# A change to a kernel

A Trainium2 kernel in Tile. Each change is traced through the code before it is run; then its result is given, and at the end why.

## The inputs

From the reference program:

~~~python
D_MODEL = 1024
BATCH = 1
SEQ = 128
DEPTH = 1
DEC_BATCH = 1
DEC_SEQ = 512
PAST_LEN = 128
F32 = jnp.float32
GRID_W = 64
POS_BASE = 10000.0
EPS = 1e-6
N_DIR = 2
D_MIX = D_MODEL
N_MIXERS = 4
GROUP_W = D_MIX // N_MIXERS
D_FF = -(-8 * D_MODEL // (3 * 256)) * 256
HY_W = GROUP_W
HY_IN = 3 * HY_W
HY_SHORT = 3
HY_BANDS = 16
HY_EMB = 1 + 2 * HY_BANDS
HY_HIDDEN = 64
HY_DECAY_TARGET = 1e-2
HY_FAST = 0.3
HY_SLOW = 1.5
SSD_HEADDIM = 64
SSD_INNER = GROUP_W
SSD_HEADS = SSD_INNER // SSD_HEADDIM
SSD_GROUPS = 2
SSD_STATE = 64
SSD_CONV = 4
SSD_CHUNK = 64
SSD_XBC = SSD_INNER + 2 * SSD_GROUPS * SSD_STATE
SSD_IN = SSD_INNER + SSD_XBC + N_DIR * SSD_HEADS
LRU_W = GROUP_W
LRU_HEADS = 4
LRU_HD = LRU_W // LRU_HEADS
LRU_CONV = 4
LRU_C = 8.0
LRU_IN = 2 * LRU_W
GDN_HEAD_DIM = 64
GDN_HEADS = GROUP_W // GDN_HEAD_DIM
GDN_CONV = 4
GDN_CHUNK = 64
GDN_IN = 4 * GROUP_W + 2 * N_DIR * GDN_HEADS
IN_W = HY_IN + SSD_IN + LRU_IN + GDN_IN
_first_inputs = setup_inputs
~~~

## The kernel

This version passes the check below. Parts that the changes do not touch are left out, as marked.

~~~python
import math
from contextlib import ExitStack
import numpy as np
import concourse.bass as bass
import concourse.bacc as bacc
import concourse.tile as tile
from concourse import mybir
from concourse.bass_utils import run_bass_kernel_spmd
F32 = mybir.dt.float32
F32R = mybir.dt.float32r
AF = mybir.ActivationFunctionType
ALU = mybir.AluOpType
AX = mybir.AxisListType
PSUM = bass.MemoryType.PSUM
DRAM = bass.MemoryType.DRAM
P = 128
D = 1024
KT = 8
NLAT = 512
NCTX = 128
NT = 5
NTOK = 640
FF = 2816
FT = FF // P
EPS = 1e-6
XW = 645
CW = 642
# ... lines 28 to 31 left out
RAWB = 4
PRI = {'start': -944, 'mod00': 2696, 'hyk11': 1265, 'mod0b': 2465, 'ln1': 1628, 'mod01': 2955, 'ln1a': 167, 'mod02': -718, 'ln1b': 103, 'pcb': 223, 'ln1c': 1485, 'hyk10': 417, 'psj': 1862, 'zs0': 2044, 'zm0': -455, 'zs1': 881, 'zm1': 8, 'zs2': -414, 'zm2': 393, 'ze': 1399, 'dt': 933, 'g_k0': 2123, 'g_k1': 2629, 'g_kch': 972, 'lru_x0': 1527, 'hyk1b': 1451, 'lru_x1': 1575, 'hyk20': 544, 'hyk21': 1740, 'hyk22': 1814, 'hyk23': 1707, 'hyk24': 1990, 'g_kc2': 276, 'g_q0': 2384, 'lru_m': 2899, 'lru_k': 1498, 'g_q1': 5036, 'lru_m0': 406, 'lru_m1': 2421, 'g_0': 4095, 'g_N1': 163, 'g_A1': 1465, 'lru_g0': 2433, 'lru_f1': 3633, 'lru_g1': 2240, 'g_N3': 705, 'g_A3': 334, 'lru_f0': 1412, 'g_N2': 541, 'g_A2': 635, 'g_v0': 548, 'g_v1': 2397, 'g_N0': 172, 'g_A0': 2820, 'lru_h0': 2965, 'lru_h1': 2619, 'g_N4': 593, 'g_A4': 618, 'ssd_i0': 2774, 'lru_q': 2553, 'lru_e0': 1709, 'ssd_i1': 2822, 'lru_e1': 2530, 'g_vt': 1745, 'lru_s': 2094, 'g_nq': 2189, 'ssd_i3': 2918, 'ssd_i2': 2870, 'gz1': 3762, 'hy_v0': 1937, 'gz0': 2627, 'hy_10': 4373, 'mod20': 2831, 'g_base': -389, 'hy_v1': 2055, 'hy_11': 2440, 'mod21': 1302, 'g_mg': 2913, 'hy_00': 2567, 'mod22': 2350, 'hy_01': 2595, 'mod23': 1837, 'g_m4': 1148, 'g_m03': 1303, 'g_m12': 2034, 'g_scan': 3264, 'ssd_0': 3102, 'g_u40': 2369, 'g_u41': 2320, 'g_u00': 1882, 'g_u01': 2336, 'g_u30': 557, 'g_u31': 2358, 'g_u10': 2369, 'g_u11': 2380, 'g_u20': 1806, 'g_u21': 2402, 'g_s40': 4492, 'g_s41': 2958, 'mod40': 2376, 'ssd_p4': 5380, 'mod41': 2698, 'g_s00': 601, 'g_s31': 2981, 'ssd_p0': 3161, 'g_s10': 2343, 'g_s21': 2586, 'mod42': 2634, 'g_o4': 2441, 'g_f4': 2509, 'ssd_p3': 3197, 'mod30': 1471, 'ssd_p1': 3326, 'g_s20': 2566, 'g_s11': 3455, 'mod43': 307, 'g_o1': 2401, 'g_f1': 1956, 'g_s30': 2992, 'ssd_p2': 2893, 'g_s01': 3006, 'g_o3': -46, 'g_f3': 2760, 'mod31': 4255, 'ssd_e': 4063, 'g_o2': 2169, 'g_f2': 883, 'g_o0': 697, 'g_f0': 1847, 'po_lru': 2438, 'po_lru1': 2582, 'mod32': 2201, 'mod33': 1666, 'po_lru0': 1699, 'po_gdn': 5099, 'po_gdn1': 5500, 'mod50': 2718, 'po_gdn0': 4149, 'po_ssd': 3645, 'mod51': 556, 'po_ssd1': 4259, 'po_ssd0': 4824, 'hy_c': 4288, 'hy_t': 3649, 'hy_f4': 2554, 'mod52': 89, 'hy_f3': 2521, 'hy_f1': 2545, 'hy_f2': 2488, 'hy_f0': 2124, 'hy_y1': 664, 'hy_y0': 4124, 'gam': 412, 'po_x4': 1254, 'po_x1': 4228, 'po_x2': 4233, 'po_x0': 3441, 'po_x3': 3747, 'po_s': 2293, 'out04': 482, 'out01': 2542, 'out02': 9821, 'out00': 8067, 'out03': 6014, 'out14': 2981, 'out11': 4232, 'out12': 6019, 'out10': 3671, 'out13': 5720, 'ln2': 3582, 'mod53': -782, 'ffn': 2467}
RG = {'px': 1, 'pplru': 1, 'ppgdn': 1, 'pkv': 1, 'psz': 1}
PRLOG = []
ROWS = {}
NRA = 10
_r = 0
for _n, _c in (("c", 1), ("c_ctx", 1), ("g_mix", 1), ("g_ffn", 1), ("b_mod", 6),
               ("hy_conv", 3), ("gdn_conv", 4), ("ssd_conv", 4), ("lru_conv", 4), ("lru_b_r", 2), ("lru_b_i", 2),
               ("lru_lambda", 2), ("ssd_norm", 1), ("state_lru", 2), ("gdn_norm", 1)):
    ROWS[_n] = _r
    _r += _c
NROW = _r
def c642(t):
    return t * P if t < 4 else NLAT + 2
def make_consts():
# ... lines 48 to 82 left out
    def parts(x):
        hi = (x.view(np.uint32) & np.uint32(0xffffe000)).view(f32)
        return hi, x - hi
# ... lines 86 to 94 left out
    for j, m in enumerate((np.eye(P), le, le.T, cc, sc, np.ones((P, P)))):
# ... lines 96 to 122 left out
    out["k_m16"] = m16
    return out
def body(nc, tc, I, O, dbg=()):
    ctx = ExitStack()
    with ctx:
        _body(ctx, nc, tc, I, O, dbg)
def _body(ctx, nc, tc, I, O, dbg):
    V, S, G, PE, SY = nc.vector, nc.scalar, nc.gpsimd, nc.tensor, nc.sync
    def PR(name):
        if name in PRI:
            tc.cur_priority = PRI[name]
        PRLOG.append((name, tc.cur_priority))
    def dump(name, ap):
        if name in dbg:
# ... lines 137 to 145 stand in the diff
    pa = ctx.enter_context(tc.tile_pool(name="pa", bufs=5, space=PSUM))
    def psi(name):
        return pip.tile([P, 512], F32, tag="ip", name=name)
    def ps(name):
        return pa.tile([P, 512], F32, tag="a", name=name)
    def ring(k, dflt):
        return (psi, ps)[RG.get(k, dflt)]
    PR("start")
    ident = cp.tile([P, P], F32, name="ident")
    pack = cp.tile([P, 5, P], F32, tag="pack", name="pack")
    cols = cp.tile([P, 5], F32, name="cols")
    m16 = cp.tile([P, 2, 32], F32, name="m16")
    mskr = cp.tile([P, 3, P], F32R, name="mskr")
    colv = cp.tile([P, KT, NROW], F32, name="colv")
    R = ROWS
    NRB = NROW - NRA
    utri, ltri, ccx, scx, ones = (pack[:, j, :] for j in range(5))
# ... lines 163 to 166 left out
    wst = ctx.enter_context(tc.tile_pool(name="wst", bufs=2))
    cvp = ctx.enter_context(tc.tile_pool(name="cvp", bufs=1))
    mix_s = ctx.enter_context(ExitStack())
    mixp = mix_s.enter_context(tc.tile_pool(name="mixp", bufs=1))
# ... lines 171 to 192 left out
    ft = kp.tile([33, NTOK], F32, tag="ft", name="ft")
    w1 = kp.tile([33, 64], F32, name="w1")
    w2 = kp.tile([64, 64], F32, name="w2")
    rws = [(rowa[R[nm]:R[nm] + ap.shape[0], :ap.shape[1]], ap) for nm, ap in (
# ... lines 197 to 199 left out
    with tc.high_priority(offset=9000):
        for dst, src in (xl[0], (posc, I["k_posc"]), (oh, I["k_oh"]), (posr, I["k_posr"]), xl[1], rws[0], rws[1], (ident, I["k_pack"][:, 0]),
                         xl[2], *rws[2:], xl[3], xl[4]):
            SY.dma_start(dst, src)
        st = [("raw", RAWB), ("hi", 2), ("raw", RAWB), ("lo", 2)]
# ... lines 205 to 208 left out
    for c0, nm in ((0, "hy_b1"), (1, "hy_b2")):
        G.dma_start(hyc[:, c0:c0 + 1], I[nm].rearrange("o k -> k o"))
    G.dma_start(hyc[:, 2:4], I["hy_freq"][0].rearrange("j k -> k j"))
    G.dma_start(w2, I["hy_w2"][0])
    mh = cp.tile([P, 1], F32, name="mh")
    V.memset(mh, -0.5)
    last_pow = [None]
    def rpow(ap):
        m = mh[:, :]
        for _ in range(len(ap.shape) - 2):
            m = m[:, None]
        last_pow[0] = G.tensor_tensor(ap, ap, m.to_broadcast(list(ap.shape)), op=ALU.pow)
    def rstd_(dst, ss, n, eps=EPS):
        V.tensor_scalar(dst, ss, 1.0 / n, eps, op0=ALU.mult, op1=ALU.add)
        rpow(dst)
    xs_dram = dp.tile([P, NT, D], F32, name="xs_dram")
    ss5 = cp.tile([P, NT], F32, name="ss5")
# ... lines 226 to 228 left out
    for t in range(NT):
# ... lines 230 to 235 left out
        S.activation(sqj, xt[:, t, :], AF.Square, accum_out=ss5[:, t:t + 1])
    with tc.issue_after(last_pos.ins):
        pca = ps("pca")
        for b in range(KT):
            PE.transpose(pca[:, b * NRA:(b + 1) * NRA], rowa[:, b * P:(b + 1) * P], ident[:NRA, :NRA])
        V.tensor_copy(colv[:, :, 0:NRA], pca[:, :KT * NRA].rearrange("p (b r) -> p b r", b=KT))
    sc2 = cp.tile([P, KT, 32], F32, name="sc2")
    V.memset(sc2, 0.0)
    S.activation(sc2[:, :, 0:2], colv[:, :, R["c"]:R["c"] + 2], AF.Silu)
    modc = cp.tile([P, 2, KT, 2], F32, name="modc")
    gb = cp.tile([P, 2, KT], F32, name="gb")
    for j_, (nm, i_) in enumerate((("g_mix", 1), ("g_ffn", 4))):
        V.scalar_tensor_tensor(gb[:, j_], colv[:, :, R["b_mod"] + i_], 1.0, colv[:, :, R[nm]], op0=ALU.add, op1=ALU.mult)
    rstd_(ss5, ss5, D)
    with tc.issue_after(last_pow[0].ins):
        def ldrow(name, ap, w):
            n = ap.shape[0]
            r = R[name] - NRA
# ... lines 254 to 261 left out
        ldrow("ssd_norm", I["ssd_norm"], 256)
        ldrow("state_lru", I["state_lru"][0, 0], 256)
        G.dma_start(m16, I["k_m16"])
        g4 = I["gdn_norm"][:, None, :].to_broadcast([1, 4, 64])
        r_ = R["gdn_norm"] - NRA
        G.dma_start(rowb[r_:r_ + 1, :256].rearrange("p (h d) -> p h d", h=4), g4)
    tt(dg, ident[:, None].to_broadcast([P, NT, P]), ss5[:, :, None].to_broadcast([P, NT, P]), ALU.mult)
    def sin_layer(src, w, j0, name, pool=psi):
        out = kp.tile([64, NTOK], F32, tag=name, name=name)
        nn = kp.tile([64, NTOK], F32, tag="h1n", name=name + "n")
        for j in range(2):
            pm = pool(f"{name}{j}")
            PE.matmul(pm[:64, :320], w, src[:, j * 320:(j + 1) * 320], start=True, stop=True)
            V.tensor_scalar(out[:, j * 320:(j + 1) * 320], pm[:64, :320], hyc[:, j0:j0 + 1], hyc[:, 2 + j0:3 + j0], op0=ALU.add, op1=ALU.mult)
        V.tensor_scalar(nn, out, 1.0 / (2 * math.pi), MAGIC, op0=ALU.mult, op1=ALU.add)
        V.tensor_scalar(nn, nn, MAGIC, None, op0=ALU.subtract)
# ... lines 278 to 283 left out
        S.activation(out, out, AF.Sin)
        return out
    gs_m = cp.tile([P, KT, 2], F32, name="gs_m")
    gs_f = cp.tile([P, KT, 2], F32, name="gs_f")
# ... lines 288 to 294 left out
    def mod_part(i, c0, w, wms):
        nk = KT // len(wms)
        nm_ = f"{i}_{c0}"
        pm = ring("mod", 0)(f"pm{nm_}")
# ... lines 299 to 302 left out
        S.copy(mr[:, :w], pm[:, :w])
        pmt = ring("modt", 0)(f"pmt{nm_}")
        n = w // P
        ks = slice(c0 // P, c0 // P + n)
        if i in (2, 5):
            SY.dma_start(mr[2:3, :w], I["b_mod"][:, i * D + c0:i * D + c0 + w])
            PE.matmul(pmt[:2, :w], sel2, mr[:, :w], start=True, stop=True)
            S.copy(mr[:2, :w], pmt[:2, :w])
# ... lines 311 to 314 left out
        src = pmt[:, 0:2 * n].rearrange("p (k g) -> p k g", k=n)
        if i in MSLOT:
            tt(modc[:, MSLOT[i], ks], src, colv[:, ks, R["b_mod"] + i:R["b_mod"] + i + 1].to_broadcast([P, n, 2]), ALU.add)
        else:
            dst, nm, j = (gs_m, "g_mix", 0) if i == 1 else (gs_f, "g_ffn", 1)
            tt(dst[:, ks], src, colv[:, ks, R[nm]:R[nm] + 1].to_broadcast([P, n, 2]), ALU.mult)
            tt(dst[:, ks], dst[:, ks], gb[:, j, ks, None].to_broadcast([P, n, 2]), ALU.add)
# ... lines 322 to 326 left out
    hhi = mp.tile([P, KT, NTOK], F32R, tag="hhi", name="hhi")
    hlo = mp.tile([P, KT, NTOK], F32R, tag="hlo", name="hlo")
    def ln_T(x_t, dg, gsc, sh, pool, tag, hhi, hlo, kts):
        for kt in kts:
# ... lines 331 to 334 left out
            hf = pool.tile([P, NTOK], F32, tag=tag, bufs=2, name=f"hf{kt}")
            S.activation(hf[:, :512], pt0, AF.Identity, bias=sh[:, kt, 0:1], scale=gsc[:, kt, 0:1])
            V.tensor_scalar(hf[:, 512:], pt1[:, (kt % 4) * P:(kt % 4 + 1) * P], gsc[:, kt, 1:2], sh[:, kt, 1:2], op0=ALU.mult, op1=ALU.add)
            last_ev[0] = S.copy(hhi[:, kt], hf)
            last_ev[1] = V.tensor_tensor(hlo[:, kt], hf, hhi[:, kt].bitcast(F32), op=ALU.subtract)
# ... lines 340 to 346 left out
    def pcb_f():
        pcb_ = ps("pcb")
        for b in range(KT):
            PE.transpose(pcb_[:, b * NRB:(b + 1) * NRB], rowb[:, b * P:(b + 1) * P], ident[32:32 + NRB, 32:32 + NRB])
        V.tensor_copy(colv[:, :, NRA:], pcb_[:, :KT * NRB].rearrange("p (b r) -> p b r", b=KT))
        for r0, n in ((R["gdn_conv"], 8), (R["gdn_norm"], 1)):
            V.tensor_scalar(colv[:, :, r0:r0 + n], colv[:, :, r0:r0 + n], 0.5, None, op0=ALU.mult)
# ... lines 354 to 370 left out
    after(last_mt[0], lambda: (PR("pcb"), pcb_f(), PR("ln1c"), lnk(range(4, KT))))
# ... lines 372 to 377 left out
    rsA = mixp.tile([P, CW], F32, tag="CT", name="rsA")
    rsB = mixp.tile([P, CW], F32, tag="BT", name="rsB")
# ... lines 380 to 388 left out
    lds = [lambda: zload(0),
# ... lines 390 to 392 left out
           lambda: [(bc[:, c0:c0 + 8], I[nm].rearrange("o d h -> o (d h)").to_broadcast([P, 8]))
                    for c0, nm in ((0, "ssd_dt_bias"), (8, "gdn_dt_bias"), (24, "ssd_a_log"), (32, "gdn_a_log"))],
           lambda: [(pack, I["k_pack"][:, 1:])]]
    last_z = last_dma[0]
    with tc.high_priority(offset=9000):
        for f in lds:
            for dst, src in f():
                with tc.issue_after(last_z.ins):
                    last_z = SY.dma_start(dst, src)
# ... lines 402 to 407 left out
    def load_w(src, name, shape3):
        with tc.high_priority(offset=HPW):
            return load_w_(src, name, shape3)
    def load_w_(src, name, shape3, spare=False):
        raw = wst.tile([P, 1024], F32, tag="raw", bufs=RAWB, name="r_" + name)
        hi, lo = (wst.tile([P, 1024], F32R, tag="raw" if spare else tg, bufs=RAWB if spare else 2, name=tg[0] + "_" + name) for tg in ("hi", "lo"))
        a, b = shape3
        f = lambda t: t[:, :a * b].rearrange("p (a b) -> p a b", a=a)
        SY.dma_start(f(raw), src)
        split(raw[:, :a * b], hi[:, :a * b], lo[:, :a * b])
        return f(hi), f(lo)
    def inproj(col0, name):
        wh, wl = load_w(w_in[:, col0:col0 + P].rearrange("(k p) c -> p k c", p=P), name, (KT, P))
        out = []
        for j in range(2):
            pj = pip.tile([P, 512], F32, tag="ip", name=f"ip_{name}_{j}")
            c = slice(j * 320, (j + 1) * 320)
# ... lines 425 to 446 left out
            V.scalar_tensor_tensor(out, th, 1.0, out, op0=ALU.add, op1=ALU.mult)
            G.memset(xpd[:, 514:516], 0.0)
    def conv_(pj, wrow, blk, ntap, out):
        xpd = xpads[cnt[0] % 2]
        cnt[0] += 1
        S.copy(xpd[:, 2:322], pj[0][:, :320])
        S.copy(xpd[:, 322:514], pj[1][:, :192])
        S.copy(xpd[:, 516:644], pj[1][:, 192:320])
        left = ntap // 2
        w = lambda j: colv[:, blk, R[wrow] + j:R[wrow] + j + 1]
        S.mul(out, xpd[:, 2 - left:2 - left + CW], w(0))
        for j in range(1, ntap):
            o = 2 - left + j
            V.scalar_tensor_tensor(out, xpd[:, o:o + CW], w(j), out, op0=ALU.mult, op1=ALU.add)
# ... lines 461 to 466 stand in the diff
    grd = dp.tile([32, 2, NT, P], F32, name="grd")
    def log1p_(dst, e, w, l, r):
        V.tensor_scalar(w, e, 1.0, None, op0=ALU.add)
        S.activation(l, w, AF.Ln)
        V.reciprocal(r, w)
        V.tensor_scalar(w, w, -1.0, None, op0=ALU.add)
        tt(w, e, w, ALU.subtract)
        tt(w, w, r, ALU.mult)
        tt(dst, l, w, ALU.add)
    qk_s = ctx.enter_context(ExitStack())
    qkp = qk_s.enter_context(tc.tile_pool(name="qkp", bufs=1))
    gk = ExitStack()
    gkp = gk.enter_context(tc.tile_pool(name="gkp", bufs=1))
    PR("psj")
    xr_ = rv3(rsB, 0, NT, 24)
    zt = mixp.tile([P, 1280], F32, tag="zt", name="zt").rearrange("p (t c) -> p t c", t=NT)
    pzz = [(psi if t < 3 else ps)(f"pzz{t}") for t in range(NT)]
    for q, (k0, nk) in enumerate(ZK):
        PR(f"zs{q}")
        if True:
            hi, lo = (wst.tile([P, 1024], F32R, tag=tg, bufs=nb, name=f"{tg}_z{q}")
                      for tg, nb in ((("hi", 2), ("lo", 2)) if q < 2 else (("raw", RAWB),) * 2))
            rv = zraw[q]
            hv, lv = (a[:, :nk * 280].rearrange("p (k c) -> p k c", k=nk) for a in (hi, lo))
            for src, c in ((rv, slice(0, 256)), (wsm[:, k0:k0 + nk], slice(256, 280))):
                S.copy(hv[:, :, c], src)
                tt(lv[:, :, c], src, hv[:, :, c].bitcast(F32), ALU.subtract)
# ... lines 494 to 501 left out
    for t in range(NT):
        tt(xr_[:, t], pzz[t][:, 256:280], bc[:, 0:24], ALU.add)
        S.activation(zt[:, t], pzz[t][:, :256], AF.Silu)
# ... lines 505 to 509 left out
    knT = gkp.tile([P, 2, NTOK], F32, name="knT")
# ... lines 511 to 515 left out
    def norms(dst2, r, name):
        pnm = ring(name, 0)(name)
        for i in range(2):
            sq = cvp.tile([P, CW], F32, tag="tmp", bufs=1, name=f"{name}{i}")
            S.activation(sq, dst2[i], AF.Square)
            for t in range(NT):
                PE.matmul(pnm[:, t * 4 + i * 2:t * 4 + i * 2 + 2], sq[:, cs_(t)], blk2, start=True, stop=True)
        V.tensor_scalar(r, pnm[:, :20].rearrange("p (t c) -> p t c", t=NT), EPS, None, op0=ALU.add)
        rpow(r)
# ... lines 525 to 534 left out
    xc = [mixp.tile([P, CW], F32, tag=("BT", "CT")[i], name=f"xc{i}") for i in range(2)]
# ... lines 536 to 538 left out
    def lru_g(i):
# ... lines 540 to 542 left out
        S.copy(gt[i][:, 0:320], pj[0][:, :320])
        S.copy(gt[i][:, 320:512], pj[1][:, :192])
        S.copy(gt[i][:, 514:642], pj[1][:, 192:320])
    xsT = {}
    bct = {}
    def ssd_in(blk):
        PR(f"ssd_i{blk}")
        if blk < 2:
            dst = xsT[blk] = mixp.tile([P, CW], F32, tag=f"xsT{blk}", name=f"xsT{blk}")
        else:
            nm = ("BT", "CT")[blk - 2]
            dst = bct[nm] = mixp.tile([P, CW], F32, tag=nm, name=nm)
# ... lines 555 to 565 left out
    S.activation(ee, ee, AF.Exp, scale=-1.0)
    log1p_(sp, ee, ww, ln, rw)
    lnw = rv3(rsA, 248, NT, 16).rearrange("p t (m e) -> p t m e", m=2)
    V.scalar_tensor_tensor(lnw[:, :, 1], xr_[:, :, 16:24], 0.0, sp[:, :, 16:24], op0=ALU.min, op1=ALU.subtract)
    V.scalar_tensor_tensor(sp, xr_, 0.0, sp, op0=ALU.max, op1=ALU.add)
# ... lines 571 to 573 left out
    tt(ac, sp[:, :, 0:16], nea[:, None, :].to_broadcast([P, NT, 16]), ALU.mult)
    acf = ac.rearrange("p t c -> p (t c)")
    ptot = ps("ptot")
    PE.matmul(ptot[:, :80], ones, acf, start=True, stop=True)
# ... lines 578 to 585 left out
    tt(grw[:, :, 1], lflat, gflat, ALU.subtract)
# ... lines 587 to 594 left out
    for t in range(NT):
        PE.transpose(pgr[t // 4][:32, (t % 4) * P:(t % 4 + 1) * P], grw[:, t].rearrange("p a c -> p (a c)"), ident)
    for pg_, t0, n in ((pgr[0], 0, 4), (pgr[1], 4, 1)):
        src = pg_[:32, :n * P].rearrange("p (t c) -> p t c", t=n)
        S.copy(gh[:, t0:t0 + n], src)
        tt(gl[:, t0:t0 + n], src, gh[:, t0:t0 + n].bitcast(F32), ALU.subtract)
# ... lines 601 to 603 left out
    def decay_setup(LT, RT, m):
        V.memset(LT.bitcast(F32), 1.0)
        G.memset(RT.bitcast(F32), 0.0)
        for d in range(2):
            r0 = 16 + m * 8 + d * 4
            G.dma_start(LT[32 * d:32 * d + 8], grd[r0:r0 + 4].rearrange("h a t c -> (h a) t c"))
            G.dma_start(RT[32 * d:32 * d + 8], I["k_rt"][:, None].to_broadcast([8, 2, 4, P]))
    cnt_d = [0]
    def decay_rows(RT, m, t):
        b = cnt_d[0] % 2
        cnt_d[0] += 1
        for d in range(2):
            G.dma_start(RT[32 * d + 8:32 * d + 10, b], grd[m * 8 + d * 4:m * 8 + d * 4 + 4, :, t].rearrange("h a c -> a h c"))
        return b
    def decay_T(out, LT, RT, b, t, name, d, pool=ps):
        r = slice(32 * d, 32 * d + 10)
        pe_ = pool(f"{name}{d}")
        PE.matmul(pe_, LT[r, t], RT[r, b].rearrange("p h c -> p (h c)"), start=True, stop=False)
        PE.matmul(pe_, mskr[:, 0], mskr[:, None, 1 + d].to_broadcast([P, 4, P]), start=False, stop=True)
        S.activation(out.rearrange("p h c -> p (h c)"), pe_, AF.Exp)
    mixed = {}
    def cs_(t):
        return slice(c642(t), c642(t) + P)
    def hf2(b):
        return slice(b * 64, b * 64 + 64)
# ... lines 629 to 632 left out
    def mixdump(nm):
        for i in range(2):
            if "d_mix_" + nm in dbg:
                SY.dma_start(O["d_mix_" + nm].rearrange("p (i t) -> p i t", i=2)[:, i], mixed[nm][i])
# ... lines 637 to 732 left out
        for t0, n in ((0, 4), (4, 1)):
# ... lines 734 to 744 left out
    for gi, nm in enumerate(("lru_w_r", "lru_w_i")):
# ... lines 746 to 761 left out
        S.activation(l1, l1, AF.Exp, scale=-1.0)
# ... lines 763 to 765 left out
    V.tensor_scalar(kan, kap, 4.0, None, op0=ALU.mult)
# ... lines 767 to 787 left out
        V.tensor_scalar(g2_, g2_, 0.044715, 1.0, op0=ALU.mult, op1=ALU.add)
        tt(g2_, g2_, gt[i], ALU.mult)
        last_th[0] = S.activation(g2_, g2_, AF.Tanh, scale=math.sqrt(2.0 / math.pi))
        V.scalar_tensor_tensor(gt[i], g2_, 1.0, gt[i], op0=ALU.add, op1=ALU.mult)
# ... lines 792 to 848 left out
    def EN(t):
        rb = decay_rows(gRT, 1, t)
        pkk, pkq = {}, {}
        for d in range(2):
            PR(f"g_N{t}")
            E = Eh[cnt_e[0] % 3]
# ... lines 855 to 883 left out
    def gate_proj(blk):
        PR(f"gz{blk}")
        pj = inproj(2824 + blk * P, f"gz{blk}")
        for j in range(2):
            zv = zgT[:, blk, j * 320:(j + 1) * 320]
# ... lines 889 to 894 left out
    V.tensor_scalar(rq, rq, 0.125, None, op0=ALU.mult)
# ... lines 896 to 969 left out
    bl = lambda b: slice(b * 32, b * 32 + 32)
# ... lines 971 to 973 left out
    def g_merge(tg, ts_):
        PR(f"g_m{tg}")
        tl = list(range(NT))[ts_]
# ... lines 977 to 982 left out
        for d in range(2):
            for q in range(4):
                (V, G)[d].tensor_tensor(BD[d][bl(q), :nt, :, bl(q)], Nm[bl(q), ts_, d, :, bl(q)], m16[bl(q), d][:, None, None, :].to_broadcast([32, nt, 4, 32]), op=ALU.mult)
        for d, k, t, h, c in its:
            PE.matmul(pg[:, c:c + 32], BD[d][:, k, h], T1v[:, d, t, h], start=True, stop=True)
        for d in range(2):
            for q in range(4):
                S.copy(BD[d][bl(q), :nt, :, bl(q)], vw(pg[bl(q), d * nt * P:(d + 1) * nt * P]))
# ... lines 991 to 993 left out
        for d in range(2):
            cd = slice(d * nt * P, (d + 1) * nt * P)
            tt(U0v[:, d, ts_], U0v[:, d, ts_], vw(pu[:, cd]), ALU.subtract)
            for t in tl:
                V.transpose(T1v[:, d, t], U0v[:, d, t])
            for q in range(4):
                S.copy(U[bl(q), ts_, d, :, bl(q)], U0v[bl(q), d, ts_])
            for b in (2 * d, 2 * d + 1):
                o = (b - 2 * d) * 32
                S.copy(T64[bl(b), ts_, :, o:o + 32], T1v[bl(b), d, ts_])
        for d in range(2):
# ... lines 1005 to 1009 left out
            cd = slice(d * nt * P, (d + 1) * nt * P)
            for f, s in pairs[d]:
                S.copy(Gc[d][bl(s), ts_], vw(pg[bl(s), cd]))
# ... lines 1013 to 1019 left out
            for f, s in pairs[d]:
                S.mul(U[bl(f), ts_, d, :, bl(s)], vw(pu[bl(f), cd]), -1.0)
            f, s = pairs[d][d]
            o = f * 32 - d * 64
            S.mul(T64[bl(s), ts_, :, o:o + 32], vw(pt_[bl(s), cd]), -1.0)
        for d in range(2):
            f, s = d, 1 - d
            for k, t in enumerate(tl):
                for h in range(4):
                    c = (k * 4 + h) * 64
                    PE.matmul(pg[hf2(s), c:c + 64], Nm[hf2(f), t, d, h, hf2(s)], T64[hf2(f), t, h, :], start=True, stop=True)
            S.copy(G2[hf2(s), :nt], vw(pg[hf2(s), :nt * 256]))
            for k, t in enumerate(tl):
                for h in range(4):
                    c = (k * 4 + h) * 64
                    PE.matmul(pu[hf2(f), c:c + 64], G2[hf2(s), k, h, :], U[hf2(s), t, d, h, hf2(s)], start=True, stop=True)
            S.mul(U[hf2(f), ts_, d, :, hf2(s)], vw(pu[hf2(f), :nt * 256]), -1.0)
    mod_q(2, 1)
    gate_proj(1)
    g_merge("4", slice(4, 5))
# ... lines 1040 to 1044 left out
    g_merge("03", slice(0, 4, 3))
    g_merge("12", slice(1, 3))
# ... lines 1047 to 1054 left out
    for hh in range(2):
        V.tensor_copy(egb[hf2(hh)], etot[hf2(hh), :, 1, :, hh::2])
# ... lines 1057 to 1059 left out
    def uw(t):
        for d in range(2):
# ... lines 1062 to 1065 left out
            S.copy(un[:, t, d], pv[:, :256])
            if t < 4:
                kneg = gp3.tile([P, 256], F32, tag="kneg", bufs=2, name=f"kneg{t}{d}")
                tt(h4(kneg), h4(kn_tm[:, t]), nec[:, t, d * 4:d * 4 + 4, None].to_broadcast([P, 4, 64]), ALU.mult)
                pW = ps(f"pW{t}{d}")
                for h in range(4):
                    i = h // 2
                    PE.matmul(pW[hf2(h % 2), i * P:(i + 1) * P], kneg[:, h * 64:h * 64 + 64], U[:, t, d, h, :], start=True, stop=True)
                S.copy(U[:, t, d, 0:2], pW[:, :256].rearrange("p (i c) -> p i c", i=2))
    def step(t, d):
        PR(f"g_s{t}{d}")
        kdec = gp3.tile([P, 256], F32, tag="kdec", bufs=2, name=f"kdec{t}{d}")
        tt(h4(kdec), h4(kn_tm[:, t]), wend[:, t, 1, d, :, None].to_broadcast([P, 4, 64]), ALU.mult)
        if t < 4:
            pw = [ps(f"pw{t}{d}{r}") for r in range(2)]
            for hh in range(2):
                for i in range(2):
                    PE.matmul(pw[hh][:, i * 64:i * 64 + 64], U[hf2(hh), t, d, i, :], Sg[hf2(hh), t, d, i, :], start=True, stop=True)
            for hh in range(2):
                o = un4[:, t, d, :, hh]
                tt(o, o, pw[hh][:, :P].rearrange("p (i v) -> p i v", i=2), ALU.add)
# ... lines 1087 to 1090 left out
        for h in range(4):
            i = h // 2
            PE.matmul(pS[hf2(h % 2), i * 64:i * 64 + 64], kdec[:, h * 64:h * 64 + 64], un[:, t, d, h * 64:h * 64 + 64], start=True, stop=True)
# ... lines 1094 to 1097 left out
        else:
            so = gp3.tile([P, 2, 64], F32, tag="so", bufs=2, name=f"so{d}")
            S.copy(so, pS[:, :P].rearrange("p (i v) -> p i v", i=2))
            SY.dma_start(O["new_state_gdn"][0, 0, d].rearrange("(i h) k v -> (h k) i v", i=2), so)
    og = kn_tm
    def outp(t):
        PR(f"g_o{t}")
        at = gp3.tile([P, 2, 4, P], F32, tag="att", bufs=2, name=f"att{t}")
        SY.dma_start(at, at_d[:, t])
        po = ps(f"po{t}")
        for h in range(4):
            for d in range(2):
                PE.matmul(po[:, h * 64:h * 64 + 64], at[:, d, h, :], un[:, t, d, h * 64:h * 64 + 64], start=(d == 0), stop=(d == 1))
        S.copy(og[:, t], po[:, :256])
# ... lines 1112 to 1114 left out
    def outq(t):
        pq = [ps(f"pq{t}{r}") for r in range(2)]
        for hh in range(2):
            for d in range(2):
                for i in range(2):
                    c = (d * 2 + i) * 64
                    PE.matmul(pq[hh][:, c:c + 64], qT[i][hf2(hh), cs_(t)], Sg[hf2(hh), t, d, i, :], start=True, stop=True)
        for h in range(4):
            c = slice(h * 64, h * 64 + 64)
# ... lines 1124 to 1129 left out
    def finish(t):
        PR(f"g_f{t}")
        pz = ps(f"pz{t}")
        sqo = pz[:, 256:512]
        S.activation(sqo, og[:, t], AF.Square)
        V.tensor_reduce(osq[:, t], h4(sqo), axis=AX.X, op=ALU.add)
        tt(ro[:, t], rq2[:, t], osq[:, t], ALU.mult)
        rstd_(ro[:, t], ro[:, t], 64)
        tt(ro[:, t], ro[:, t], rq[:, t], ALU.mult)
        tt(h4(og[:, t]), h4(og[:, t]), ro[:, t, :, None].to_broadcast([P, 4, 64]), ALU.mult)
        for i in range(2):
            PE.transpose(pz[:, i * P:(i + 1) * P], og[:, t, i * P:(i + 1) * P], ident)
        tk = slice(t * P, (t + 1) * P)
        V.scalar_tensor_tensor(zgT[:, :, tk], pz[:, :256].rearrange("p (i c) -> p i c", i=2), colv[:, 0, R["gdn_norm"]:R["gdn_norm"] + 1],
                               zgT[:, :, tk], op0=ALU.mult, op1=ALU.mult)
    uw(4)
    uw(2)
    uw(3)
    uw(1)
    step(4, 0)
    uw(0)
    PR("ssd_0")
    BT, CT = bct["BT"], bct["CT"]
    sa = ExitStack()
    sq_ = sa.enter_context(tc.tile_pool(name="sq_", bufs=1, side="right"))
# ... lines 1155 to 1181 stand in the diff
    selr = sq_.tile([42, P], F32R, name="selr")
    G.dma_start(selr, I["k_sel"])
    def ssd_prep(t):
        c = slice(c642(t), c642(t) + P)
        px = ring("px", 0)(f"px{t}")
        for i in range(2):
            PE.transpose(px[:, i * P:(i + 1) * P], xsT[i][:, c], ident)
# ... lines 1189 to 1213 stand in the diff
            for d in range(2):
                po = ring("pso", 0)(f"pso{d}")
                for i in range(2):
                    PE.matmul(po[:, i * 64:(i + 1) * 64], x_[:, d, i * P:(i + 1) * P], Btm[:, t, i * 64:(i + 1) * 64], start=True, stop=True)
                so = sq_.tile([P, 2, 64], F32, tag="sso", bufs=2, name=f"sso{d}")
                V.tensor_copy(so, po[:, :P].rearrange("p (i n) -> p i n", i=2))
                for i in range(2):
                    SY.dma_start(O["new_state_ssd"][0, 0, d, 2 * i:2 * i + 2].rearrange("h p n -> (h p) n"), so[:, i, :])
            return
        for d in range(2):
            V.tensor_copy(dec[hf2(d), t], etot[hf2(d), t, 0, d])
        pst = ring("pst", 0)(f"pst{t}")
        for d in range(2):
            for g in range(2):
                PE.matmul(pst[hf2(d), g * P:(g + 1) * P], Btm[:, t, hf2(g)], x_[:, d, g * P:(g + 1) * P], start=True, stop=True)
# ... lines 1229 to 1235 stand in the diff
        tt(ce.rearrange("p (g h) c -> p g h c", g=2), ce.rearrange("p (g h) c -> p g h c", g=2),
           Cd[:, :, None, t * P:(t + 1) * P].to_broadcast([P, 2, 2, P]), ALU.mult)
        Ce[t] = ce
    def ssd_state(d, t):
        n = t + 1 if d == 0 else t - 1
# ... lines 1241 to 1257 stand in the diff
    step(4, 1)
    step(3, 1)
    PR("ssd_p0")
    ssd_prep(0)
    mod_q(4, 2)
    step(1, 0)
    step(2, 1)
    PR("ssd_p3")
    ssd_prep(3)
# ... lines 1267 to 1278 stand in the diff
    outp(3)
    outp(2)
    outp(0)
    PR("ssd_e")
    for i in range(3):
# ... lines 1284 to 1301 stand in the diff
    g3.close()
    ga.close()
    gk.close()
    pp_s = ExitStack()
    ppp = pp_s.enter_context(tc.tile_pool(name="ppp", bufs=1, side="right"))
    torder = (4, 1, 2, 0, 3)
    x2 = {}
    x2s = [(mixp, "gt0"), (mixp, "gt1"), (qkp, "qT0"), (qkp, "qT1")] + [(ppp, f"x2{k}") for k in range(6)]
    def out_w(k0, nm, hf):
        c = slice(hf * 512, (hf + 1) * 512)
        return load_w(I["w_out"][0, k0 * P:(k0 + 2) * P, c].rearrange("(k p) c -> p k c", p=P), f"o{nm}{hf}", (2, 512))
    def out_mm(po, parts, tk):
        n, last = 0, 6 * len(parts) - 1
        for hi, lo, w in parts:
            for i in range(2):
                for a, b in ((hi, w[0]), (hi, w[1]), (lo, w[0])):
                    PE.matmul(po, a[:, i, tk], b[:, i], start=(n == 0), stop=(n == last))
                    n += 1
    mphl = {}
    def out_split(nm):
# ... lines 1322 to 1328 stand in the diff
        w = out_w(k0, nm, hf)
        for t in torder:
            po = ring(f"pp{nm}", 0)(f"pp{nm}{hf}{t}")
            out_mm(po, ((hi, lo, w),), slice(t * P, (t + 1) * P))
            if (t, hf) not in x2:
# ... lines 1334 to 1339 stand in the diff
    mod_q(3, 2)
    mod_q(3, 3)
    out_part("lru", 4, 0)
    mod_q(5, 0)
    PR("hy_c")
    c4 = [[ppp.tile([P, 2, 512], F32R, name=f"c4{nm}{k}") for k in range(2)] for nm in ("hi", "lo")]
    for j in range(2):
        for k in range(2):
            G.dma_start(c4[j][k], I["k_c4"][j, :, 2 * k:2 * k + 2])
    csh, csl = ((lambda k, j=j: c4[j][k // 2][:, k % 2]) for j in range(2))
    yA = mp.tile([P, 5120], F32R, tag="hhi", name="yA")
    yB = mp.tile([P, 5120], F32R, tag="hlo", name="yB")
    v24 = lambda a: a.rearrange("p (q k c) -> p q k c", q=2, k=4)
    zh, zl, pqh, pql = v24(yA[:, 0:2048]), v24(yB[:, 0:2048]), v24(yA[:, 2048:4096]), v24(yB[:, 2048:4096])
# ... lines 1354 to 1358 left out
    zr, zc_pq = (ppp.tile([P, 2, 512], F32, name=nm) for nm in ("zr", "zc_pq"))
    zc = zc_pq[:, 0, :256]
    PQ = zc_pq[:, 1].rearrange("p (q c) -> p q c", q=2)
    for i in range(2):
        S.copy(zr[:, i], zz[i][:, 0:512][:, ::-1])
    for t in range(NT):
        pz = ps(f"pyz{t}")
        for i in range(2):
            PE.transpose(pz[:, i * P:(i + 1) * P], zz[i][:, cs_(t)], ident)
            if t < 4:
                PE.transpose(pz[:, 256 + i * P:256 + (i + 1) * P], zr[:, i, t * P:(t + 1) * P], ident)
        if t < 4:
            v2 = pz.rearrange("p (q c) -> p q c", q=2)
            S.copy(zh[:, :, t], v2)
            tt(zl[:, :, t], v2, zh[:, :, t].bitcast(F32), ALU.subtract)
        else:
            S.copy(zc, pz[:, :256])
    mod_q(3, 1)
    out_split("ssd")
    def hy_f(f):
# ... lines 1379 to 1401 left out
        tt(Ks[:, 0], Ks[:, 0], t1[:, 0], ALU.subtract)
        if f < 4:
            S.copy(pqh[:, :, f], Ks)
            tt(pql[:, :, f], Ks, pqh[:, :, f].bitcast(F32), ALU.subtract)
    def hy_y(i):
        PR(f"hy_y{i}")
        ch = slice(i * P, (i + 1) * P)
        py = ps(f"hpy{i}")
        n = 0
        for f in range(4):
            for q in range(2):
                for a, b in ((pqh, csh), (pqh, csl), (pql, csh)):
                    PE.matmul(py, a[:, q, f, ch], b(f) if q == 1 else b(f)[:, ::-1], start=(n == 0), stop=(n == 23))
                    n += 1
        tt(zz[i][:, 0:512], py, x0[i][:, 0:512], ALU.mult)
# ... lines 1417 to 1420 left out
    out_part("ssd", 2, 1)
# ... lines 1422 to 1425 left out
    for g in range(2):
        for j in range(2):
            SY.dma_start(gam[g][j].rearrange("p (k c) -> p k c", k=4), gad[0, g, j * 512:(j + 1) * 512].rearrange("(k c) -> k c", k=4)[None].to_broadcast([P, 4, P]))
    def x2_pre(t):
# ... lines 1430 to 1432 left out
        for hf in range(2):
            c = slice(hf * 512, (hf + 1) * 512)
            tt(x2[t, hf], x2[t, hf], gam[t // 4][hf], ALU.mult)
            G.tensor_tensor(x2[t, hf], x2[t, hf], xr[:, c], op=ALU.add)
# ... lines 1437 to 1439 left out
    out_part("ssd", 2, 0)
# ... lines 1441 to 1446 left out
    mixed["hy"] = [z[:, :NTOK] for z in zz]
    mixdump("hy")
# ... lines 1449 to 1454 left out
    mfh, mfl = (ppp.tile([P, 2, NTOK], F32R, tag=tg, name=f"{tg}_hy") for tg in ("mph", "mpl"))
    for i in range(2):
        split(mixed["hy"][i], mfh[:, i], mfl[:, i])
    ss2 = cp.tile([P, NT], F32, name="ss2")
    ss2b = cp.tile([P, NT, 2], F32, name="ss2b")
    dg2 = fp3.tile([P, NT, P], F32, name="dg2")
    def final(hf):
        wt = out_w(0, "hy", hf)
        for t in torder:
            PR(f"out{hf}{t}")
            po = ring("op", 0)(f"op{hf}{t}")
            out_mm(po, ((mfh, mfl, wt),), slice(t * P, (t + 1) * P))
            tm = fp3.tile([P, NTOK], F32, tag="tm", bufs=2, name=f"tm{hf}{t}")[:, :512]
            tt(tm, po, gam[t // 4][hf], ALU.mult)
            tt(x2[t, hf], x2[t, hf], tm, ALU.add)
            S.activation(tm, x2[t, hf], AF.Square, accum_out=ss2b[:, t, hf:hf + 1])
            SY.dma_start(xs_dram[:, t, hf * 512:(hf + 1) * 512], x2[t, hf])
            if hf:
                tt(ss2[:, t:t + 1], ss2b[:, t, 0:1], ss2b[:, t, 1:2], ALU.add)
                rstd_(ss2[:, t:t + 1], ss2[:, t:t + 1], D)
                V.tensor_scalar(dg2[:, t], ident, ss2[:, t:t + 1], None, op0=ALU.mult)
# ... lines 1476 to 1480 left out
    h2h = mp.tile([P, KT, NTOK], F32R, tag="hhi", name="h2h")
    h2l = mp.tile([P, KT, NTOK], F32R, tag="hlo", name="h2l")
    x2k = lambda t, kt: x2[t, kt // 4][:, (kt % 4) * P:(kt % 4 + 1) * P]
    for hf in range(2):
# ... lines 1485 to 1492 left out
    ahi = acp.tile([P, FT, NTOK], F32R, name="ahi")
    alo = acp.tile([P, FT, NTOK], F32R, name="alo")
    for f in range(FT):
        c = slice(f * P, (f + 1) * P)
        pgu = []
        for nm in ("w_gate", "w_up"):
            wh, wl = load_w(I[nm][0, :, c].rearrange("(k p) c -> p k c", p=P), f"{nm}{f}", (KT, P))
            pj = []
            for j in range(2):
                q = (pip if nm == "w_gate" else pa).tile([P, 512], F32, tag="ip" if nm == "w_gate" else "a", name=f"{nm}{f}{j}")
                cc = slice(j * 320, (j + 1) * 320)
# ... lines 1504 to 1510 left out
        act = acp.tile([P, NTOK], F32, tag="act", bufs=2, name=f"act{f}")
        for j in range(2):
            cc = slice(j * 320, (j + 1) * 320)
            S.activation(act[:, cc], pgu[0][j][:, :320], AF.Silu)
            tt(act[:, cc], act[:, cc], pgu[1][j][:, :320], ALU.mult)
        split(act, ahi[:, f], alo[:, f])
# ... lines 1517 to 1519 left out
    for g in range(2):
        SY.dma_start(aux[:, g].rearrange("p (k c) -> p k c", k=KT), gad[1, g].rearrange("(k c) -> k c", k=KT)[None].to_broadcast([P, KT, P]))
    SY.dma_start(aux[:, 2], I["g_final"][None, :].to_broadcast([P, D]))
    ss3 = cp.tile([P, NT], F32, name="ss3")
# ... lines 1524 to 1535 left out
    for hf in range(2):
        c = slice(hf * 512, (hf + 1) * 512)
        po = [ps(f"dn{hf}{t}") for t in range(NT)]
# ... lines 1539 to 1579 left out
    I = {n: nc.dram_tensor(n, a.shape, mybir.dt.from_np(a.dtype), kind="ExternalInput").ap() for n, a in arrays.items()}
# ... lines 1581 to 1585 left out
~~~

## The check

Each version is built for the chip and then run in the instruction-level simulator with its race detector on. The run must end, and the outputs must be finite and agree with the reference within bounds. A version can fail by a data race, a semaphore race, a deadlock, NaN or inf, wrong values, a read of memory that it has not written, or a refusal by the build. The simulator fills memory that was never written with NaN and refuses most reads of bytes that still belong to an earlier tile. Tile gives a tile its slot at its first write; tiles of one tag take their slots in the order in which the code first writes them, while other ready work may be reordered; a deadlock over slots is found when the kernel is built. The race detector takes semaphore waits and drains, with what follows from them, as order. Queue order serves between TensorE's matmuls and transposes, except in the row-tile case below; on another engine it does not order a compute instruction's write after an earlier compute instruction's read, whatever the distance. It also counts as data races, when nothing orders them, two engines on one PSUM bank and 32-partition quadrant, reads included; two matmuls from different row tiles of one tiling mode into one bank and quadrant; and two Pool instructions in which different Q7 cores both read or both write the same 16 partitions, the cores being counted from each operand's start partition. A wait on an engine's compute instruction covers its earlier compute instructions. Most reads of SBUF or PSUM bytes last written under another tensor's name are refused, padding included.

## Change 1, to the kernel above

~~~diff
--- before.py
+++ after.py
@@ -137,9 +137,13 @@
             SY.dma_start(O[name], ap)
     def tt(out, a, b, op):
         V.tensor_tensor(out, a, b, op=op)
-    def split(src, hi, lo):
-        S.copy(hi, src)
-        tt(lo, src, hi.bitcast(F32), ALU.subtract)
+    def split(src, hi, lo, scale=None):
+        if scale is None:
+            S.copy(hi, src)
+            tt(lo, src, hi.bitcast(F32), ALU.subtract)
+        else:
+            S.mul(hi, src, scale)
+            V.scalar_tensor_tensor(lo, src, scale, hi.bitcast(F32), op0=ALU.mult, op1=ALU.subtract)
     cp = ctx.enter_context(tc.tile_pool(name="cp", bufs=1))
     dp = ctx.enter_context(tc.tile_pool(name="dp", bufs=1, space=DRAM))
     pip = ctx.enter_context(tc.tile_pool(name="pip", bufs=3, space=PSUM))
@@ -461,6 +465,7 @@
     sp = cp.tile([P, NT, 24], F32, name="sp")
     gcc = cp.tile([P, NT, 2, 2, 4], F32, name="gcc")
     egc = cp.tile([P, NT, 8], F32, name="egc")
+    ssy = cp.tile([P, NT], F32, name="ssy")
     nec = cp.tile([P, NT, 8], F32, name="nec")
     wend = cp.tile([P, NT, 2, 2, 4], F32, name="wend")
     etot = cp.tile([P, NT, 2, 2, 4], F32, name="etot")
@@ -1155,27 +1160,27 @@
     ssA = mp.tile([P, 5120], F32, tag="hhi", name="ssA")
     ssB = mp.tile([P, 5120], F32, tag="hlo", name="ssB")
     tv_ = lambda a, o, t, c: a[:, o:o + t * c].rearrange("p (t c) -> p t c", t=t)
-    yt, xtm = tv_(ssA, 0, NT, 256), tv_(ssA, 1280, NT, 256)
-    Cd, Sin = tv_(ssA, 2560, 2, 512), tv_(ssA, 3584, 4, 256)
+    xtm = tv_(ssA, 0, NT, 256)
+    Cd, Sin = tv_(ssA, 1280, 2, 512), tv_(ssA, 2304, 4, 256)
     for d in range(2):
         for g in range(2):
             SY.dma_start(Cd[hf2(d), g, :], CT[hf2(g), 0:512])
     dskip = sq_.tile([P, 4], F32, name="dskip")
     SY.dma_start(dskip, I["ssd_d"].to_broadcast([P, 4]))
     for i in range(2):
-        s0 = tv_(ssA, 4864 + i * P, 2, 64)
+        s0 = tv_(ssA, 3328 + i * P, 2, 64)
         SY.dma_start(s0, I["state_ssd"][0, 0, :, 2 * i:2 * i + 2].rearrange("d h p n -> (h p) d n"))
         p0 = ring("p0", 0)(f"p0{i}")
         PE.transpose(p0[:, :P], s0.rearrange("p d n -> p (d n)"), ident)
         for d in range(2):
             V.tensor_copy(Sin[hf2(d), 0 if d == 0 else 3, i * P:(i + 1) * P], p0[hf2(d), :P])
-    dD = tv_(ssA, 4608, 4, P)
-    tt(dD, ident[:, None, :].to_broadcast([P, 4, P]), dskip[:, :, None].to_broadcast([P, 4, P]), ALU.mult)
+    dcol = sq_.tile([P, 2], F32, name="dcol")
+    for hh in range(2):
+        V.tensor_copy(dcol[hf2(hh)], dskip[hf2(hh), hh::2])
     Btm = cvp.tile([P, CW], F32, tag="tmp", bufs=1, name="Btm")[:, :NTOK].rearrange("p (t c) -> p t c", t=NT)
     xw = {}
     Ce = {}
     dec = sq_.tile([P, 4, 4], F32, name="dec")
-    ssy = sq_.tile([P, NT], F32, name="ssy")
     sLT = sq_.tile([42, NT, P], F32R, name="LT0")
     sRT = sq_.tile([42, 2, 4, P], F32R, name="RT0")
     decay_setup(sLT, sRT, 0)
@@ -1189,25 +1194,7 @@
         PE.transpose(px[:, 256:384], BT[:, c], ident)
         S.copy(xtm[:, t], px[:, :256])
         S.copy(Btm[:, t], px[:, 256:384])
-        ts_ = 0 if t == 4 else t % 2
-        E = tv_(ssB, ts_ * 1024, 2, 512).rearrange("p d (h c) -> p d h c", h=4)
-        rb = decay_rows(sRT, 0, t)
-        for d in range(2):
-            decay_T(E[:, d], sLT, sRT, rb, t, f"sd{t}", d, ring("sd", 0))
-        pcb = [ring("pcb", 0)(f"pcb{t}{g}") for g in range(2)]
-        for g in range(2):
-            PE.matmul(pcb[g][:, :P], BT[hf2(g), c], CT[hf2(g), c], start=True, stop=True)
-        tt(E[:, 0], E[:, 0], E[:, 1], ALU.add)
-        M = E[:, 1]
-        for g in range(2):
-            tt(M[:, 2 * g:2 * g + 2], E[:, 0, 2 * g:2 * g + 2], pcb[g][:, None, :P].to_broadcast([P, 2, P]), ALU.mult)
-        py = ring("pyd", 0)(f"pyd{t}")
-        for h in range(4):
-            hs = slice(h * 64, (h + 1) * 64)
-            PE.matmul(py[:, hs], M[:, h, :], xtm[:, t, hs], start=True, stop=False)
-            PE.matmul(py[:, hs], dD[:, h, :], xtm[:, t, hs], start=False, stop=True)
-        S.copy(yt[:, t], py[:, :256])
-        x_ = tv_(ssB, 4096 + ts_ * 512, 2, 256)
+        x_ = tv_(ssB, 4096 + (0 if t == 4 else t % 2) * 512, 2, 256)
         for d in range(2):
             tt(h4(x_[:, d]), h4(xtm[:, t]), wend[:, t, 0, d, :, None].to_broadcast([P, 4, 64]), ALU.mult)
         if t == 4:
@@ -1229,7 +1216,24 @@
         cs = sq_.tile([P, 256], F32, tag="cst", bufs=4, name=f"cst{t}")
         S.copy(cs, pst[:, :256])
         xw[t] = cs
-        ce = tv_(ssB, 2048 + t * 512, 4, P)
+    def ssd_main(t):
+        c = slice(c642(t), c642(t) + P)
+        ts_ = 0 if t == 4 else t % 2
+        E = tv_(ssB, ts_ * 1024, 2, 512).rearrange("p d (h c) -> p d h c", h=4)
+        rb = decay_rows(sRT, 0, t)
+        for d in range(2):
+            decay_T(E[:, d], sLT, sRT, rb, t, f"sd{t}", d, ring("sd", 0))
+        pcb = ring("pcb", 0)(f"pcb{t}")
+        for g in range(2):
+            PE.matmul(pcb[:, g * P:(g + 1) * P], BT[hf2(g), c], CT[hf2(g), c], start=True, stop=True)
+        tt(E[:, 0], E[:, 0], E[:, 1], ALU.add)
+        M = E[:, 1]
+        tt(M.rearrange("p (g h) c -> p g h c", g=2), E[:, 0].rearrange("p (g h) c -> p g h c", g=2),
+           pcb[:, :256].rearrange("p (g c) -> p g c", g=2)[:, :, None].to_broadcast([P, 2, 2, P]), ALU.mult)
+        xw["M", t] = M
+        if t == 4:
+            return
+        ce = tv_(ssB, 2048 + ts_ * 512, 4, P)
         pce = ring("pce", 0)(f"pce{t}")
         PE.matmul(pce, selr, sRT[:, rb].rearrange("p h c -> p (h c)"), start=True, stop=True)
         S.activation(ce.rearrange("p h c -> p (h c)"), pce, AF.Exp)
@@ -1241,17 +1245,34 @@
         r = hf2(d)
         tt(h4(Sin[r, n]), h4(Sin[r, t]), dec[r, t, :, None].to_broadcast([64, 4, 64]), ALU.mult)
         tt(Sin[r, n], Sin[r, n], xw[t][r], ALU.add)
+    yT = zt.rearrange("p t (i c) -> p t i c", i=2)
     def ssd_out(t):
+        c = slice(c642(t), c642(t) + P)
         py = ring("py", 0)(f"py{t}")
-        if t < 4:
-            for h in range(4):
-                PE.matmul(py[:, h * 64:(h + 1) * 64], Ce[t][:, h, :], Sin[:, t, h * 64:(h + 1) * 64], start=True, stop=True)
-            tt(yt[:, t], yt[:, t], py[:, :256], ALU.add)
-        tt(yt[:, t], yt[:, t], zt[:, t], ALU.mult)
-        S.activation(py[:, 256:], yt[:, t], AF.Square, accum_out=ssy[:, t:t + 1])
+        zv, yv = (py[:, o:o + 256].rearrange("p (i c) -> p i c", i=2) for o in (0, 256))
+        for i in range(2):
+            PE.transpose(zv[:, i], zt[:, t, i * P:(i + 1) * P], ident)
+        M = xw["M", t]
+        for i in range(2):
+            for hh in range(2):
+                h = 2 * i + hh
+                PE.matmul(yv[hf2(hh), i], xtm[:, t, h * 64:(h + 1) * 64], M[:, h, :], start=True, stop=(t == 4))
+            if t < 4:
+                for hh in range(2):
+                    h = 2 * i + hh
+                    PE.matmul(yv[hf2(hh), i], Sin[:, t, h * 64:(h + 1) * 64], Ce[t][:, h, :], start=False, stop=True)
+        for i in range(2):
+            V.scalar_tensor_tensor(yT[:, t, i], xsT[i][:, c], dcol[:, i:i + 1], yv[:, i], op0=ALU.mult, op1=ALU.add)
+        tt(yT[:, t], yT[:, t], zv, ALU.mult)
+        sq = tv_(ssA, 3584 + (t % 2) * 256, 2, P)
+        S.activation(sq, yT[:, t], AF.Square)
+        for i in range(2):
+            PE.matmul(py[:, 0:2], sq[:, i], ones[:, 0:2], start=(i == 0), stop=(i == 1))
+        V.tensor_scalar(ssy[:, t:t + 1], py[:, 0:1], 1.0 / 256, EPS, op0=ALU.mult, op1=ALU.add)
     mod_q(4, 0)
     PR("ssd_p4")
     ssd_prep(4)
+    ssd_main(4)
     ssd_out(4)
     step(0, 0)
     mod_q(4, 1)
@@ -1267,12 +1288,14 @@
     mod_q(3, 0)
     PR("ssd_p1")
     ssd_prep(1)
+    ssd_main(1)
     step(2, 0)
     outp(4)
     step(1, 1)
     outp(1)
     PR("ssd_p2")
     ssd_prep(2)
+    ssd_main(2)
     step(3, 0)
     mod_q(4, 3)
     step(0, 1)
@@ -1284,18 +1307,11 @@
         ssd_state(0, i)
         ssd_state(1, 3 - i)
     for t in (1, 2, 0, 3):
+        if t in (0, 3):
+            ssd_main(t)
         ssd_out(t)
-    rstd_(ssy, ssy, 256)
-    for t in range(NT):
-        V.tensor_scalar(yt[:, t], yt[:, t], ssy[:, t:t + 1], None, op0=ALU.mult)
-    for i in range(2):
-        for t0, n in ((0, 4), (4, 1)):
-            pz = ring("psz", 0)(f"psz{i}{t0}")
-            for t in range(n):
-                PE.transpose(pz[:, t * P:(t + 1) * P], yt[:, t0 + t, i * P:(i + 1) * P], ident)
-            S.mul(xsT[i][:, t0 * P:(t0 + n) * P], pz[:, :n * P], colv[:, i, R["ssd_norm"]:R["ssd_norm"] + 1])
-    mixed["ssd"] = [xsT[i][:, :NTOK] for i in range(2)]
-    mixdump("ssd")
+    rpow(ssy)
+    mixed["ssd"] = [yT[:, :, i] for i in range(2)]
     mixed["gdn"] = [zgT[:, i] for i in range(2)]
     mixdump("gdn")
     sa.close()
@@ -1322,7 +1338,11 @@
         PR(f"po_{nm}")
         mphl[nm] = hi, lo = [ppp.tile([P, 2, NTOK], F32R, tag=tg, name=f"{tg}_{nm}") for tg in ("mph", "mpl")]
         for i in range(2):
-            split(mixed[nm][i], hi[:, i], lo[:, i])
+            if nm == "ssd":
+                split(mixed[nm][i], *(a[:, i].rearrange("p (t c) -> p t c", t=NT) for a in (hi, lo)),
+                      scale=colv[:, i, R["ssd_norm"]:R["ssd_norm"] + 1])
+            else:
+                split(mixed[nm][i], hi[:, i], lo[:, i])
     def out_part(nm, k0, hf):
         hi, lo = mphl[nm]
         PR(f"po_{nm}{hf}")
@@ -1334,6 +1354,8 @@
                 pool, tg = x2s.pop(0)
                 x2[t, hf] = pool.tile([P, 512], F32, tag=tg, name=f"x2{t}{hf}")
                 S.copy(x2[t, hf], po)
+            elif nm == "ssd":
+                V.scalar_tensor_tensor(x2[t, hf], po, ssy[:, t:t + 1], x2[t, hf], op0=ALU.mult, op1=ALU.add)
             else:
                 tt(x2[t, hf], x2[t, hf], po, ALU.add)
     out_split("lru")
~~~

### Trace

1. Hunks in order.
- `split` gains `scale`: `S.mul` into F32R `hi`, `scalar_tensor_tensor` into `lo`.
- `ssy` moves from pool `sq_` to `cp`.
- `ssA` is laid out anew: `xtm` 0, `Cd` 1280, `Sin` 2304, `s0` 3328. `yt` and `dD` go; `dcol` [128, 2] comes.
- `ssy` leaves `sq_`.
- The decay, `pcb` and `pyd` block leaves `ssd_prep`.
- New `ssd_main`: one PSUM tile `pcb{t}` for both groups; `ce` now indexed by `ts_`.
- `ssd_out` rewritten: `py` holds `zv` (columns 0:256) and `yv` (256:512); `yT` aliases `zt`; `sq` at `ssA` 3584.
- `ssd_main(4)`, `ssd_main(1)`, `ssd_main(2)` are called after their preps.
- `ssd_main(0)` and `ssd_main(3)` are called in the last loop; `psz` transposes go; `rpow(ssy)`.
- `out_split` scales the ssd part by `ssd_norm`; `out_part` scales `po` by `ssy`.

2. Do the new `ssA` regions overlap? `xtm` 0:1280, `Cd` 1280:2304, `Sin` 2304:3328, `s0` 3328:3456 and 3456:3584, `sq` 3584:3840 and 3840:4096. All are disjoint and below 5120. In `ssB`: `E` 0:1024 and 1024:2048, `ce` 2048:2560 and 2560:3072, `x_` 4096:5120. No overlap and no access out of bounds.

3. Is a two-slot `E` or `ce` overwritten before `ssd_out` reads it? Code order: `ssd_main(4)` slot 0, `ssd_out(4)` reads it; `ssd_main(1)` slot 1; `ssd_main(2)` slot 0; then `ssd_out(1)` reads slot 1, `ssd_out(2)` reads slot 0; `ssd_main(0)` slot 0 follows `ssd_out(2)`, then `ssd_out(0)`; `ssd_main(3)` slot 1, then `ssd_out(3)`. Every writer of a slot comes after the last reader of its previous content, and these are ranges of one tile whose accesses Tile tracks. The line `if t in (0, 3): ssd_main(t)` inside the loop is what keeps this order. `rb` comes from `decay_rows` in the same call that reads `sRT[:, rb]`, so it stays consistent.

4. The `pcb` tile. Before the change:
`pcb = [ring("pcb", 0)(f"pcb{t}{g}") for g in range(2)]`, two tiles, each a [128, 512] fp32 tile, which is 2 KiB per partition, one bank each.
After: `pcb = ring("pcb", 0)(f"pcb{t}")` and
`PE.matmul(pcb[:, g * P:(g + 1) * P], BT[hf2(g), c], CT[hf2(g), c], start=True, stop=True)`.
First call, t = 4: `c642(4)` = 514, so `c` = 514:642.
- g = 0: operands on partitions 0:64, K = 64, output partitions 0:128, columns 0:128.
- g = 1: operands on partitions 64:128, K = 64, output partitions 0:128, columns 128:256.

5. Which array tiles are these? The Trainium skill (TensorE: Matmul & The Clock Gate) states that the row position of a matmul's tile follows the start partition of `lhsT` and `rhs`, and that matmuls in distinct row groups run concurrently. So g = 0 is row tile 0 and g = 1 is row tile 64. Both have 64 rows and 128 columns, hence one tiling mode. Both write all four quadrants of one bank.

6. Does anything separate them? They are consecutive trips of `for g in range(2)`, with no instruction between them in the code. They write disjoint columns, and no read by another engine stands between the two. The only order is the TensorE queue, and the check states that queue order does not serve across row tiles. The Trainium skill (PSUM — Partial Sum Buffer) states that different row tiles may not access one bank at the same time, that software has to synchronise them, and that a different address in the same bank and quadrant still collides. The first reader, the `tt` into `M`, waits for both and orders neither against the other. Should the scheduler slot other TensorE work between them, that adds queue order only, unless that work carries a wait from which the first matmul's completion follows. The check names this case as a data race: two matmuls from different row tiles of one tiling mode into one bank and quadrant. It arises in `ssd_main(4)` and again for t = 1, 2, 0, 3.

7. The values in `pcb`, apart from the race. Each matmul has `start=True, stop=True`; the second start clears bits and leaves columns 0:128 intact. The view [P, 2, 2, P] pairs heads 0, 1 with g = 0 and heads 2, 3 with g = 1, as the old loop did. One PSUM input only in that `tt`.

8. Accumulation in `ssd_out`, i = 0, t = 1. hh = 0: start into partitions 0:64, columns 256:384, clearing bits on quadrants 0 and 1. hh = 1: start into partitions 64:128, quadrants 2 and 3. Then both `Sin` matmuls add with `start=False`. By the PSUM page a start clears only the quadrants it writes, so hh = 1 leaves the bits of hh = 0 set. For i = 1 the starts clear the bits of columns 256:384 after their groups are complete; data stays. All operands span 128 partitions from 0, so these are column tiles of one row tile. No conflict here.

9. Reuse of `py` columns 0:2. The chain is: PE writes; two `scalar_tensor_tensor` read `yv`; `tt` reads `zv` and writes `yT`; `S.activation(sq, yT[:, t], AF.Square)` waits for it; the matmul into `py[:, 0:2]` waits for `sq`. The VectorE reads of the bank are thereby complete before TensorE writes it again. `yT[:, t]` overwrites `zt[:, t]` after the transposes, since the wait on the later `yv` matmuls covers the earlier PE instructions.

10. Arithmetic. `yv[hf2(hh), i]` = `xtm` head slice transposed times `M[:, h]`, shape [64 channels, 128 tokens], the transpose of the old `py`. `dcol[hf2(hh)]` takes `dskip` columns hh and hh + 2, so `dcol[p, i]` = D of head 2i + hh; all 128 × 2 elements are written. `sq[:, i]` as stationary against `ones[:, 0:2]` sums 256 channels per token, with tokens on partitions; 1/256, `EPS` and `rpow` give the old rstd. All five columns of `ssy` are written before `rpow(ssy)`.

11. `ssy` in `out_part`. The scale is applied only in the `elif`. If ssd were the first writer of `x2[t, hf]`, the scale would be lost. `out_part("lru", 4, 0)` is printed before the ssd calls; the call for half 1 lies in lines left out. `ssy` in `cp` survives `sa.close()`.

12. `zt` is now read at `out_split("ssd")`. It has its own tag `zt` in `mixp`, and `x2s` reuses `gt0`, `gt1`, `qT0`, `qT1` only. `yA` and `yB` take `hhi` and `hlo` after `ssd_out(3)`, which needs no later tile. PSUM pressure falls: `pcb` takes one slot where it took two, and `pyd` and `psz` are gone. In the scaled `split`, source, scale and `hi` all start at partition 0 and the views are [128, 5, 128] on both sides.

13. Weighing. Steps 2, 3, 8, 9, 10 and 12 close on printed lines; step 11 leaves one unseen call, which could at most give wrong values at the end of the run. Step 6 holds: the merged `pcb{t}` receives row tile 0 and row tile 64 in one bank with queue order alone. The forecast is a data race, a PSUM bank conflict first met in `ssd_main(4)`.

Verdict before the run: it fails with a data race (chance of passing: 6 in 100).

### Result

The version failed with a data race.

~~~text
PsumBankConflict: PSUM bank conflict (core 0): PE WRITE(pcb4_3719) and the earlier PE WRITE(pcb4_3719) both use PSUM bank 0, partitions 0-31, and nothing orders them: the earlier instruction is PE instruction #2188 and engine PE is only synchronized with PE instructions through #2183. PSUM collision: two Tensor Engine matmuls from different row tiles (stationary operands at SBUF partitions 0 and 64, tiling mode 64x128) write the same PSUM bank quadrant (partitions 0-127 and 0-127) without ordering. The PE array runs different row tiles of one tiling mode concurrently; on trn2 this is NRT error 1004 (PSUM_COLLISION) at 4 or more fp32 columns per matmul and silently wrong sums at 1-2 columns.
Prior Instruction I-3720 :  PE Matmult wait:S[DVE_49]>=537 out=[dt.float32@pcb4_3719_set:[[512, 128], [1, 128]]] in=[dt.float32@CT_2093_set+514:[[642, 64], [1, 128]], dt.float32@BT_2160_set+514:[[642, 64], [1, 128]]] start_tensor_calc=True stop_tensor_calc=True tile_size=(64, 128) tile_position=(0, 0) 
Current Instruction I-3721 :  PE Matmult out=[dt.float32@pcb4_3719_set+128:[[512, 128], [1, 128]]] in=[dt.float32@CT_2093_set+41602:[[642, 64], [1, 128]], dt.float32@BT_2160_set+41602:[[642, 64], [1, 128]]] start_tensor_calc=True stop_tensor_calc=True tile_size=(64, 128) tile_position=(64, 0) 
~~~

## Trying a fix

Steps 4 to 6 found this: I-3720 and I-3721 are `ssd_main(4)`'s two `pcb4` matmuls, from row tiles (0, 0) and (64, 0), unordered in bank 0. A repair is one PSUM tile per group; no other printed line of the change mixes row tiles in one bank.

~~~diff
--- before.py
+++ after.py
@@ -1224,11 +1224,11 @@
         for d in range(2):
             decay_T(E[:, d], sLT, sRT, rb, t, f"sd{t}", d, ring("sd", 0))
-        pcb = ring("pcb", 0)(f"pcb{t}")
+        pcb = [ring("pcb", 0)(f"pcb{t}{g}") for g in range(2)]
         for g in range(2):
-            PE.matmul(pcb[:, g * P:(g + 1) * P], BT[hf2(g), c], CT[hf2(g), c], start=True, stop=True)
+            PE.matmul(pcb[g][:, :P], BT[hf2(g), c], CT[hf2(g), c], start=True, stop=True)
         tt(E[:, 0], E[:, 0], E[:, 1], ALU.add)
         M = E[:, 1]
-        tt(M.rearrange("p (g h) c -> p g h c", g=2), E[:, 0].rearrange("p (g h) c -> p g h c", g=2),
-           pcb[:, :256].rearrange("p (g c) -> p g c", g=2)[:, :, None].to_broadcast([P, 2, 2, P]), ALU.mult)
+        for g in range(2):
+            tt(M[:, 2 * g:2 * g + 2], E[:, 0, 2 * g:2 * g + 2], pcb[g][:, None, :P].to_broadcast([P, 2, P]), ALU.mult)
         xw["M", t] = M
         if t == 4:
~~~

Each group now has its own 2 KiB tile, hence its own bank, in all five `ssd_main` calls. The `ip` tag again gives two of its three slots to `pcb`, as in the passing kernel, and both are freed by the products into `M`. A slot deadlock is therefore unlikely. The remaining risk is a fault in the rewritten `ssd_out` or the late `ssy` scaling, which the first failure stopped short of testing. Chance of passing: 83 in 100.

The patched version passed the check.

The run confirms that one tile per group removes the conflict, and that the rest of the change passes with it; the patched version was not run on a chip. The patch cures the fault, because the two row tiles no longer share a bank. One tile per group was not the only possible repair: a semaphore wait between the two matmuls would also have ordered them. It gives up one part of the change, the merged `pcb` tile and its single `tt` into `M`; the split `ssd_main`, the new `ssd_out` and the late `ssy` scaling remain.

## Why change 1 failed

Two row tiles of one tiling mode may not write one PSUM bank and quadrant without a wait or an explicit drain between them, disjoint columns or not. The check states it, and the Trainium skill (PSUM — Partial Sum Buffer) agrees. Before the change, one full-bank tile per group protected these lines. By the same page, a chip would be harmed: such writes raise error 1004 at 4 or more fp32 columns, and these have 128 (not run on a chip).

The trace in hindsight. Step 6 decided it, on the operand partitions of step 4 and the row tiles of step 5, and the message names the first call, as forecast. Step 11 rested on left-out lines for the `lru` call of half 1. The patched version keeps the `elif nm == "ssd"` scaling, the two-slot `E` and `ce`, the `zt` alias and the new `ssd_out`, so its simulator pass settles the doubt of step 11 for the check. The saving of one `pcb` slot in step 12 is gone with the merge. The trace named no second fault, and the run of the patched version showed none.

To carry over. When a change merges PSUM tiles so that one evacuation covers several matmul outputs, read the start partition of each matmul's operands. Matmuls from different row tiles of one tiling mode, such as those with 64-row operands from partitions 0 and 64, must not write one bank and quadrant without a wait or an explicit drain between them, even when their columns are disjoint.
